# A change to a kernel

A Trainium2 kernel in raw Bass. Each change is traced through the code before it is run; then its result is given, and at the end why.

## The inputs

From the reference program:

~~~python
D_MODEL = 1024
BATCH = 1
SEQ = 256
DEPTH = 2
EPS = 1e-6
ROPE_THETA = 500000.0
Q_BLOCK = 128
D_FF = 2816
NEG_BIG = -1e30
FORCE_SCORE = 1e9
A_HEADS = 6
A_Q_RANK = 192
A_KV_RANK = 128
A_NOPE = 64
A_ROPE = 32
A_V = 64
B_HEADS = 6
B_KV_GROUPS = 2
B_HPG = B_HEADS // B_KV_GROUPS
B_DH = 64
B_ROT = B_DH // 4
CMP_LEN = 32
CMP_STRIDE = 16
SLC_LEN = 64
SLC_TOPN = 16
WINDOW = 512
C_HEADS = 4
C_DH = 32
C_ROT = C_DH // 4
MIX_WIDTH = A_HEADS * A_V + B_HEADS * B_DH + C_HEADS * 2 * C_DH
A_COLS = A_Q_RANK + A_KV_RANK + A_ROPE
B_COLS = B_HEADS * B_DH + 6 * B_KV_GROUPS * B_DH + 3 * B_HEADS
C_COLS = 3 * C_HEADS * 2 * C_DH
IN_COLS = A_COLS + B_COLS + C_COLS
DEPTH_2 = 1
D_MIX = 2 * D_MODEL
D_SSD = D_MIX // 2
D_SC = D_MIX - D_SSD
SSD_HEADDIM = 64
SSD_HEADS = D_SSD // SSD_HEADDIM
SSD_GROUPS = 4
SSD_HPG = SSD_HEADS // SSD_GROUPS
SSD_STATE = 128
SSD_CONV = 4
D_XBC = D_SSD + 2 * SSD_GROUPS * SSD_STATE
CHUNK = 128
SC_GROUPS = 16
SC_CONV = 3
N_META = 16
TOP_K = 2
def setup_inputs(seed=0):
    out = dict(first_inputs(seed))
    for name, value in second_inputs(seed + 1).items():
        if name != "x":
            out[name + "_2"] = value
    return out
def setup_inputs(seed=0):
    import zlib
    import numpy as np
    out = dict(_drawn_inputs(seed))
    spreads = {}
    factors = {'mla_q_norm': 6.252,
     'mla_kv_norm': 6.299,
     'nsa_pe_k': 5.56,
     'diff_sub_norm': 3.485,
     'ssd_conv_b_2': 2.965,
     'ssd_norm_2': 3.706,
     'sc_norm_2': 3.328,
     'norm_ffn_2': 3.145,
     'router_group_b_2': 4.363,
     'router_expert_b_2': 4.185,
     'norm_final_2': 2.833}
    for name, (base, spread) in spreads.items():
        noise = np.random.default_rng([zlib.crc32(name.encode()), seed]).standard_normal(out[name].shape)
        drawn = base * np.exp(spread * noise) if base else spread * noise
        out[name] = jnp.asarray(drawn.astype(out[name].dtype))
    for name, factor in factors.items():
        out[name] = (out[name] * factor).astype(out[name].dtype)
    return out
~~~

## The kernel

This version passes the check below. Parts that the changes do not touch are left out, as marked.

~~~python
from contextlib import ExitStack
import numpy as np
import concourse.bass as bass
from concourse import mybir
F32 = mybir.dt.float32
F32R = mybir.dt.float32r
BF16 = mybir.dt.bfloat16
I32 = mybir.dt.int32
ALU = mybir.AluOpType
ACT = mybir.ActivationFunctionType
AX = mybir.AxisListType.X
P = 128
D = 1024
# ... lines 14 to 16 left out
TT = T + META
FF = 2816
EPS = 1e-6
NEG = -1e30
UNIT = 2048
STEPS = FF // 256
# ... lines 23 to 39 left out
DE = 512
# ... lines 41 to 98 left out
        self.sem, self.names, self.next = sem, list(names), 0
# ... lines 100 to 103 left out
    def at(self, name, round_=0):
        return round_ * len(self.names) + (self.names.index(name) + 1)
def build(nc, a, out):
    ctx = ExitStack()
    with ctx:
        def sb(name, shape, dt=F32):
            return ctx.enter_context(nc.sbuf_tensor(name, shape, dt))
        def sem(name):
            return ctx.enter_context(nc.semaphore(name))
# ... lines 113 to 116 left out
        TMP = sb("TMP", [P, KT, TT])
        UH = sb("UH", [P, KT, TT], F32R)
        UL = sb("UL", [P, KT, TT], F32R)
        STD = sb("STD", [P, TT])
        RSTD = sb("RSTD", [P, TT])
        SG = sb("SG", [P, 2, TT])
        H = sb("H", [P, 2, TT])
        HH = sb("HH", [P, 2, TT], F32R)
        HL = sb("HL", [P, 2, TT], F32R)
        K = sb("K", [P, K_COLS])
        GC = sb("GC", [P, 96])
        CW = sb("CW", [P, 104])
        eps = sb("eps", [P, 1])
# ... lines 130 to 138 left out
        RSC = sb("RSC", [P, 2])
        MSS = sb("MSS", [P, 4])
        YS = sb("YS", [P, 2, 12])
# ... lines 142 to 147 left out
        psum = ctx.enter_context(nc.psum_tensor("psum", [P, 8, 512], F32))
        parts = {"one": arena, "two": arena, "moe": arena}
        def own(part, name, shape, dt=F32):
            size = 4
            for s in shape[1:]:
                size *= s
            if dt == BF16:
                size //= 2
            t = nc.alloc_sbuf_tensor_at(name, shape, dt, offset=parts[part])
            parts[part] += (size + 31) // 32 * 32
            return t
# ... lines 159 to 163 left out
        HH_LAST = nc.alloc_sbuf_tensor_at("HH_LAST", [P, 2, T], F32R, offset=PROJ_AT + 8 * T * 4)
        HL_LAST = nc.alloc_sbuf_tensor_at("HL_LAST", [P, 2, T], F32R, offset=PROJ_AT + 10 * T * 4)
# ... lines 166 to 190 left out
        MX = own("one", "MX", [P, 4, 3])
        SUMS = own("one", "SUMS", [P, HEADS, 2])
# ... lines 193 to 220 left out
        ZS = own("two", "ZS", [P, 2, D])
        UN_AT = parts["two"]
        XTOK = own("two", "XTOK", [P, D])
        XDT = own("two", "XDT", [P, D])
# ... lines 225 to 227 left out
        YTOK = own("two", "YTOK", [P, D])
        STATE = own("two", "STATE", [P, D])
        XDEC = own("two", "XDEC", [P, D])
# ... lines 231 to 236 left out
        DTX = own("two", "DTX", [P, 8, 48])
# ... lines 238 to 248 left out
        parts["moe"] = XS_AT
        RT = own("moe", "RT", [P, 2, 128])
        PX = own("moe", "PX", [P, 32])
        PLAN = own("moe", "PLAN", [P, 4], I32)
        POS0 = own("moe", "POS0", [P, 2])
        POSQ = own("moe", "POSQ", [P, 2])
        POSB = own("moe", "POSB", [P, T])
        SEL = own("moe", "SEL", [P, 2, P])
        SELT = own("moe", "SELT", [P, T], F32R)
        WSLOT = own("moe", "WSLOT", [P, 4])
        OH = own("moe", "OH", [P, 2, 4], BF16)
        SS = own("moe", "SS", [P, 2, 2])
# ... lines 261 to 266 stand in the diff
        assert parts["moe"] <= parts["two"]
        parts["moe"] = arena
        XTK = own("moe", "XTK", [P, 2, D])
        YTH = own("moe", "YTH", [P, D], F32R)
        YTL = own("moe", "YTL", [P, D], F32R)
        assert parts["moe"] <= YH_AT
        parts["moe"] = YH_AT
        high_x = high + [own("moe", "unit_high3", [P, UNIT], F32R)]
        low_x = low + [own("moe", "unit_low3", [P, UNIT], F32R)]
        assert parts["moe"] <= XS_AT
        OTOK = TMP[:, :, :].rearrange("p k t -> p (k t)")[:, 0:2 * D].rearrange("p (t d) -> p t d", t=2)
        unit_loaded = [sem(f"unit_loaded{i}") for i in range(3)]
        unit_high = sem("unit_high_ready")
        unit_low = sem("unit_low_ready")
        unit_used = sem("unit_used")
# ... lines 282 to 302 left out
        h_low = sem("mlp_h_low")
# ... lines 304 to 307 left out
        gains_in = sem("gain_rows_in")
        raw_loaded = [sem(f"expert_raw_loaded{i}") for i in range(8)]
        out_ready = sem("out_ready")
        out_done = sem("out_done")
# ... lines 312 to 318 left out
        def used(g, c):
            return 3 * g + (c + 4)
        def load(sp, g, c, *pieces):
            s = c % 3
            sp.wait_ge(unit_low, 3 * g + (c + 1))
            for dst, src in pieces:
                sp.dma_start(dst, src).then_inc(unit_loaded[s], 64 // len(pieces))
        def split_high(act, g, c, w=UNIT):
            s = c % 3
            act.wait_ge(unit_loaded[s], 64 * g + 64 * (c // 3 + 1))
            act.wait_ge(unit_used, 3 * g + (c + 1))
            act.activation(high[s][:, 0:w], raw[s][:, 0:w], ACT.Copy).then_inc(unit_high, 1)
        def split_low(dve, g, c, w=UNIT):
            s = c % 3
            dve.wait_ge(unit_high, 3 * g + (c + 1))
            dve.tensor_tensor(low[s][:, 0:w], raw[s][:, 0:w], high[s][:, 0:w].bitcast(F32),
                              ALU.subtract).then_inc(unit_low, 1)
        def unit_ready(pe, g, c):
            pe.wait_ge(unit_low, 3 * g + (c + 4))
# ... lines 338 to 356 left out
        def late_norm_act(act, i, gain, u=U1, unit=None):
# ... lines 358 to 364 left out
            for half in range(2):
                k = slice(4 * half, 4 * half + 4)
                act.activation(TMP[:, k, SEQ], X[:, k, SEQ], ACT.Square).then_inc(squares, 1)
        def late_std_act(act, i):
            act.wait_ge(stat, i + 1)
            act.activation(STD[:, SEQ], psum[:, 6, SEQ], ACT.Sqrt, scale=1.0 / D, bias=eps[:, :]).then_inc(std, 1)
# ... lines 371 to 383 left out
        def mlp_sp(sp, l, g, c0, wg, wu, wd, small=False):
# ... lines 385 to 405 left out
        def mlp_pe(pe, f, i, g, c0, u=U1):
            def projection(bank, g_, c, first, norm=False):
# ... lines 408 to 418 left out
                mm.then_inc(unit_used, 1)
            def down(g_, c, it, first, last=False):
                s = c % 3
                hh, hl = (HH_LAST, HL_LAST) if last else (HH, HL)
                unit_ready(pe, g_, c)
                pe.wait_ge(h_low, f * STEPS + it + 1)
                for d in range(KT):
                    for m in range(2):
                        w = slice(m * D + d * P, m * D + d * P + P)
                        mm = mm3(pe, psum[:, d // 2, (d % 2) * T:(d % 2 + 1) * T], high[s][:, w], low[s][:, w],
                                 hh[:, m, 0:T], hl[:, m, 0:T], start=(first and d % 2 == 0 and m == 0), stop=True)
                    if last and d % 2 and d < KT - 1:
                        mm.then_inc(bank_done, 1)
                mm.then_inc(unit_used, 1)
# ... lines 433 to 447 left out
        def mlp_act(act, f, i, g, c0, trig=False):
# ... lines 449 to 451 left out
            def high_step(it, dst=HH):
                act.wait_ge(h_ready, f * STEPS + it + 1)
                act.activation(dst[:, :, 0:T], H[:, :, 0:T], ACT.Copy).then_inc(h_high, 1)
# ... lines 455 to 463 left out
            if trig:
# ... lines 465 to 468 left out
                act.activation(COS[:, :, :], COS[:, :, :], ACT.Sin, scale=-1.0, bias=quarter[:, :]).then_inc(tables, 1)
            act.wait_ge(unit_used, used(g, c0 + 4))
            high_step(1)
            with act.Fori(2, STEPS - 1) as it:
# ... lines 473 to 476 left out
                act.wait_ge(unit_used, used(g + it, c0 + 1))
                high_step(it)
            last = STEPS - 1
# ... lines 480 to 484 left out
        def mlp_dve(dve, f, i, g, c0, vectors=False):
            def gate(g_, c, bank=G_BANK):
                dve.wait_ge(unit_used, used(g_, c))
                dve.tensor_tensor(SG[:, :, 0:T], two(psum[:, bank, :]), RSTD2, ALU.mult).then_inc(gate_scaled, 1)
            def product(g_, c, it, first=False, bank=U_BANK):
# ... lines 490 to 492 left out
                dve.wait_ge(unit_used, used(g_, c))
                if not first:
                    dve.wait_ge(h_low, f * STEPS + it)
                dve.tensor_tensor(H[:, :, 0:T], SG[:, :, 0:T], psum[:, bank, :].rearrange("p (m t) -> p m t", m=2),
                                  ALU.mult).then_inc(h_ready, 1)
            def low_step(it, hh=HH, hl=HL):
                dve.wait_ge(h_high, f * STEPS + it + 1)
                dve.tensor_tensor(hl[:, :, 0:T], H[:, :, 0:T], hh[:, :, 0:T].bitcast(F32), ALU.subtract)\
                   .then_inc(h_low, 1)
# ... lines 502 to 532 left out
            last = STEPS - 1
# ... lines 534 to 539 left out
        def mlp_residual(dve, f, g, c, i=None, gain=None):
            for j in range(4):
                if j < 3:
                    dve.wait_ge(bank_done, 3 * f + (j + 1))
                else:
                    dve.wait_ge(unit_used, used(g, c))
# ... lines 546 to 594 left out
        ROTS = [(slice(QB0, QB1 + 1), slice(0, 2), 1), (slice(QB2, KC + 1), slice(2, 4), 1),
# ... lines 596 to 603 left out
        OUT_WIDTH = [len(tiles) * D for tiles in OUT_TILES]
# ... lines 605 to 619 left out
        def small_loads(sp, l, group):
# ... lines 621 to 623 left out
            with nc.allow_non_contiguous_dma(reason="small vectors"):
# ... lines 625 to 644 left out
                first, last = ((0, 3), (3, 4), (4, 5), (5, len(transfers)))[group]
# ... lines 646 to 648 left out
        def mixer_sp(sp, l, g):
            rows = bass.ds(l * D, D)
            def cols(c, n):
# ... lines 652 to 703 left out
            for u, tiles in enumerate(OUT_TILES):
                c = C2 + u
                dst = raw[c % 3][:, 0:OUT_WIDTH[u]].rearrange("p (a d) -> p a d", d=D)
# ... lines 707 to 990 left out
        def mixer_act(act, l, g):
            def high_of(n):
                split_high(act, g, C1 + n, UNIT if n < PROJ_UNITS else OUT_WIDTH[n - PROJ_UNITS] if n < PROJ_UNITS + OUT_UNITS else UNIT)
            def weights(h):
                act.wait_ge(DM.sem, DM.at(f"m{h}", l))
                for t, (c0, c1) in enumerate(((0, P), (P, 3 * P))):
                    ins = act.activation(PROB[:, h % 4, c0:c1], PROB[:, h % 4, c0:c1], ACT.Exp, bias=MX[:, h % 4, t:t + 1],
                                         scale=-1.0, accum_out=SUMS[:, h, t:t + 1])
# ... lines 999 to 1002 left out
            def token_values(j, mark, col):
                act.wait_ge(unit_used, used(g, C1 + j))
                for t in range(2):
                    ins = act.activation(VB[:, t, col:col + 256], psum[:, PROJ_BANK[j], t * 256:t * 256 + 256], ACT.Copy,
                                         scale=RSC[:, t:t + 1])
# ... lines 1008 to 1127 left out
        def mixer_dve(dve, l, g, i):
# ... lines 1129 to 1141 left out
            def maxima(h):
# ... lines 1143 to 1145 left out
                for t, (c0, c1, m0) in enumerate(((0, P, K_MASK.start), (P, 3 * P, K_ZERO.start))):
                    ins = dve.tensor_tensor_reduce(out=PROB[:, h % 4, c0:c1], in0=psum[:, b, c0:c1], in1=K[:, m0:K_MASK.stop],
                                                   scale=-head_of(h)[4], scalar=3e38, op0=ALU.add, op1=ALU.min,
                                                   accum_out=MX[:, h % 4, t:t + 1])
# ... lines 1150 to 1390 left out
        def mixer_pool(pool, l):
            def cosines(n):
                src, dst, table = ROTS[n]
# ... lines 1394 to 1411 left out
        ZU, XU, SU, WU, EU = 0, 4, 12, 24, 32
# ... lines 1413 to 1425 left out
        EM = Marks(sem("hybrid_dve"), ["m_r", "wdt_l", "rs", "u0", "u1", "rs_t", "ul0", "ul1", "rstd0"]
                   + [x for j in range(8) for x in [f"x{j}"] + (["dt_raw", "dt_abs"] if j == 1 else []) + (["dt_r"] if j == 5 else [])]
                   + ["xdt0", "cums", "h0", "sc0", "state0", "xdt1", "h1", "mt10", "mt11", "mt12", "mt13", "sc1", "scn0", "sc_low0",
                      "yo1", "yd1", "yt1", "h2", "state1", "yn1", "xdt2", "sc2", "scn1", "sc_low1", "uly1", "h3", "mt20", "mt21", "mt22", "mt23",
                      "sc3", "yo2", "yd2", "yt2", "yz2", "scn2", "yn2", "sc_low2", "scn3", "sc_low3", "uly2"]
                   + ["ss_sum", "group", "position", "plan", "g_sub", "comb"])
        HM = Marks(sem("hybrid_pool"), ["res", "dt_s", "dA", "xdec0", "xdec1", "xd1", "sdec", "yz1", "xd2"])
        TOK_B = (4, 5)
        L_B = {1: (4, 5, 6, 4), 2: (7, 4, 5, 7)}
# ... lines 1435 to 1468 left out
        def hybrid_pe(pe):
            def z_unit(c):
# ... lines 1471 to 1473 left out
                for i in range(8):
                    n, kk = (i % 2, i // 2) if half == 0 else (i // 4, i % 4)
# ... lines 1476 to 1480 left out
                    dst = psum[:, 2 * half + n, :]
# ... lines 1482 to 1554 left out
            def decay_pairs(n, gq):
                for r in range(4):
                    dst = psum[:, L_B[n][gq], r * P:(r + 1) * P]
# ... lines 1558 to 1718 left out
        def hybrid_act(act):
# ... lines 1720 to 1754 left out
            for j in range(8):
                act.wait_ge(unit_used, used(G2, XU + j))
                for m in range(2):
                    ins = act.activation(XS[:, 2 * j + m, :], psum[:, bank_of(j) + m, 0:TT], ACT.Copy,
                                         scale=CW[:, 48 + 2 * j + m:49 + 2 * j + m])
# ... lines 1760 to 1781 left out
            def decay_exp(n, gq):
                act.wait_ge(QM.sem, QM.at(f"l{n}{gq}"))
                for r in range(4):
                    h = gq * 4 + r
                    ins = act.activation(MT[:, h, :], psum[:, L_B[n][gq], r * P:(r + 1) * P], ACT.Exp,
                                         bias=DTX[:, 3, n * 16 + h:n * 16 + h + 1])
                ins.then_inc(BM.sem, BM.inc(f"lt{n}{gq}"))
            def y_std(n):
# ... lines 1790 to 1793 left out
                for gq in range(4):
                    act.activation(XDT[:, gq * 256:gq * 256 + 256], YTOK[:, gq * 256:gq * 256 + 256], ACT.Square,
                                   accum_out=YS[:, n - 1, gq:gq + 1])
# ... lines 1797 to 1799 left out
            def y_high(n):
# ... lines 1801 to 1818 left out
            for i in range(12):
                j, kind = divmod(i, 3)
                c, pair = SU + i, 2 * (i % 2)
                if kind == 0:
# ... lines 1823 to 1827 left out
                    act.activation(SG[:, :, :], psum[:, pair:pair + 2, 0:TT], ACT.Copy).then_inc(BM.sem, BM.inc(f"gc{j}"))
# ... lines 1829 to 1870 left out
        def w_high(act, u):
# ... lines 1872 to 1874 left out
            act.wait_ge(unit_used, 3 * G2 + (c + 1))
# ... lines 1876 to 1879 left out
        def w_low(dve, u):
# ... lines 1881 to 1887 left out
            ins.then_inc(unit_low, 1)
        def hybrid_dve(dve):
            dve.memset(DTX[:, :, :], 0.0)
            dve.wait_ge(BM.sem, BM.at("m_std"))
            dve.reciprocal(MSS[0:META, 2:3], MSS[0:META, 1:2]).then_inc(EM.sem, EM.inc("m_r"))
            dve.wait_ge(BM.sem, BM.at("wdt_h"))
            dve.tensor_tensor(WDTL[:, :, :], WDT[:, :, :], WDTH[:, :, :].bitcast(F32), ALU.subtract).then_inc(EM.sem, EM.inc("wdt_l"))
            dve.wait_ge(BM.sem, BM.at("std"))
            dve.reciprocal(RSTD[:, SEQ], STD[:, SEQ]).then_inc(EM.sem, EM.inc("rs"))
# ... lines 1897 to 1910 left out
            for half in range(2):
                dve.wait_ge(BM.sem, BM.at(f"uh{half}"))
                k = slice(4 * half, 4 * half + 4)
                dve.tensor_tensor(UNL[:, k, :], UN[:, k, :], UNH[:, k, :].bitcast(F32), ALU.subtract).then_inc(EM.sem, EM.inc(f"ul{half}"))
            split_low(dve, G2, 4)
            dve.wait_ge(BM.sem, BM.at("std0"))
            dve.reciprocal(H[:, 0, 0:T], SG[:, 0, 0:T]).then_inc(EM.sem, EM.inc("rstd0"))
            split_low(dve, G2, 5)
            split_low(dve, G2, 6)
            for j in range(8):
# ... lines 1921 to 1941 left out
                if j == 5:
                    dve.wait_ge(HM.sem, HM.at("dt_s"))
                    dve.reciprocal(DTX[:, 4, :], DTX[:, 4, :]).then_inc(EM.sem, EM.inc("dt_r"))
# ... lines 1945 to 1992 left out
            def short_low(j):
                dve.wait_ge(BM.sem, BM.at(f"sch{j}"))
                k = slice(2 * j, 2 * j + 2)
                dve.tensor_tensor(YL[:, k, :], YSC[:, k, :], YH[:, k, :].bitcast(F32), ALU.subtract).then_inc(EM.sem, EM.inc(f"sc_low{j}"))
# ... lines 1997 to 2001 left out
            for i in range(12):
# ... lines 2003 to 2008 left out
                elif kind == 1:
# ... lines 2010 to 2012 left out
                    dve.wait_ge(unit_used, used(G2, c))
# ... lines 2014 to 2031 left out
                else:
                    if i == 8:
                        scaled_tokens(2)
                    dve.wait_ge(unit_used, used(G2, c))
# ... lines 2036 to 2087 left out
            for j in range(4):
                if j < 3:
                    dve.wait_ge(QM.sem, QM.at(f"out{j}"))
                else:
                    expert_low(dve, G2, 0)
                    dve.wait_ge(unit_used, used(G2, WU + 7))
# ... lines 2094 to 2151 left out
        GROUPS, PER_GROUP = 4, 4
        PASS_UNITS = 6 * PER_GROUP
        AHEAD = 5
        RAWS, SPLITS = 8, 4
        EB = 4 * STEPS
        h_trans = sem("expert_h_transposed")
        selected = sem("expert_selected")
        gathered = sem("expert_gathered")
        ug_high = sem("expert_ug_high")
        ug_low = sem("expert_ug_low")
        w_gathered = sem("expert_w_gathered")
        y_half = sem("expert_y_half_done")
        y_high = sem("expert_y_high")
        y_low = sem("expert_y_low")
# ... lines 2166 to 2171 stand in the diff
        h_flat = H[:, :, :].rearrange("p m t -> p (m t)")[:, 0:DE]
        sg_flat = SG[:, :, :].rearrange("p m t -> p (m t)")[:, 0:DE]
        hh4 = HH[:, :, :].rearrange("p m t -> p (m t)")[:, 0:DE].rearrange("p (m s) -> p m s", m=4)
        hl4 = HL[:, :, :].rearrange("p m t -> p (m t)")[:, 0:DE].rearrange("p (m s) -> p m s", m=4)
        def halves(ap):
            return ap.rearrange("p (b f) -> p b f", b=2)
        def last_h(j, more):
            return (hh4, hl4) if more or j < 3 else (UH[:, 0:4, 0:P], UL[:, 0:4, 0:P])
        def unit_of(j, kind, u):
            if kind < 2:
                return (4 if j else 0) + 6 * max(j - 1, 0) + 2 * kind + u
            return (8 + 6 * j if j < 3 else 22) + u
# ... lines 2184 to 2193 left out
        assert [unit_of(*x) for x in expert_order()] == list(range(PASS_UNITS))
        assert PASS_UNITS % RAWS == 0 and PASS_UNITS % SPLITS == 0
        def expert_high(act, q, g, e, free=None):
            act.wait_ge(raw_loaded[(e + 3) % RAWS], 48 * q + 16 * (e // RAWS + 1))
            act.wait_ge(unit_used, 3 * g + (EU + e) if free is None else free)
            act.activation(high_x[e % SPLITS][:, :], raw_x[(e + 3) % RAWS][:, :], ACT.Copy).then_inc(unit_high, 1)
        def expert_low(dve, g, e):
            dve.wait_ge(unit_high, 3 * g + (EU + e + 1))
            dve.tensor_tensor(low_x[e % SPLITS][:, :], raw_x[(e + 3) % RAWS][:, :], high_x[e % SPLITS][:, :].bitcast(F32),
                              ALU.subtract).then_inc(unit_low, 1)
        def expert_load(sp, group, j, kind, u):
            e = unit_of(j, kind, u)
            s = (e + 3) % RAWS
            if kind < 2:
                w = a[("expert_w_gate_2", "expert_w_up_2")[kind]]
                row = group * (PER_GROUP * D) + (j * D + u * 512)
                dst, src = raw_x[s][:, :].rearrange("p (k f) -> p k f", k=4), w[bass.ds(row, 512), :]
            else:
                row = group * (PER_GROUP * DE) + (j * DE + u * 256)
                dst, src = raw_x[s][:, :].rearrange("p (k f) -> p k f", k=2), a["expert_w_down_2"][bass.ds(row, 256), :]
            sp.dma_start(dst, src.rearrange("(k p) f -> p k f", p=P)).then_inc(raw_loaded[s], 16)
        def first_loads_sp(sp):
            sp.wait_ge(ssd_over, 1)
            sp.dma_start(GAINL[:, :], a["norm_final_2"].to_broadcast([P, D])).then_inc(gains_in, 16)
            for unit in list(expert_order())[0:5]:
                expert_load(sp, 0, *unit)
        def expert_sp(sp):
            order = list(expert_order())
            def load_some(q, group, units):
                g = G2 + q * (PASS_UNITS // 3)
                for unit in units:
                    sp.wait_ge(unit_low, 3 * g + (EU + unit_of(*unit) - RAWS + 4))
                    expert_load(sp, group, *unit)
            for e, c in ((5, EU - 2), (6, EU - 1), (7, EU - 1)):
                sp.wait_ge(unit_low, 3 * G2 + c + 4)
# ... lines 2229 to 2233 left out
            sp.wait_ge(EM.sem, EM.at("plan"))
# ... lines 2235 to 2259 left out
        def router_act(act):
# ... lines 2261 to 2271 left out
            act.activation(RS[:, 2:4], RS[:, 0:2], ACT.Sqrt, scale=1.0 / D, bias=eps[:, :]).then_inc(BM.sem, BM.inc("u_std"))
            act.activation(XTK[:, 0, 512:D], psum[:, 5, :], ACT.Copy).then_inc(BM.sem, BM.inc("xt1"))
# ... lines 2274 to 2280 left out
        def router_dve(dve):
# ... lines 2282 to 2292 left out
            dve.tensor_tensor(RS[:, 0:2], SS[:, :, 0], SS[:, :, 1], ALU.add).then_inc(EM.sem, EM.inc("ss_sum"))
# ... lines 2294 to 2337 left out
            dve.drain().then_inc(EM.sem, EM.inc("plan"))
# ... lines 2339 to 2347 left out
            dve.tensor_tensor(c(28, 32), c(56, 60), wide(60), ALU.subtract).then_inc(EM.sem, EM.inc("g_sub"))
# ... lines 2349 to 2379 left out
        def select(dve):
# ... lines 2381 to 2384 left out
            dve.tensor_scalar(POSQ[:, :], POSQ[:, :], float(P), None, ALU.subtract).then_inc(selected, 1)
# ... lines 2386 to 2411 left out
        def scatter_pe(pe, q):
            for half in range(2):
                pe.wait_ge(y_low, 2 * q + (half - 1))
                for n in range(2):
                    for part, y in enumerate((YTH, YTL)):
                        mm = pe.matmul(psum[:, SCATTER_B[n] + half, :], SELT[:, n * P:n * P + P], y[:, half * 512:half * 512 + 512],
                                       start=(part == 0), stop=(part == 1), skip_group_check=True)
                    mm.then_inc(scattered, 1)
        def add_dve(dve, q, n):
            dve.wait_ge(scattered, 4 * q + (n - 1))
            return dve.tensor_tensor(halves(XTK[:, n, :]), psum[:, SCATTER_B[n]:SCATTER_B[n] + 2, :], halves(XTK[:, n, :]), ALU.add)
        def expert_pe(pe):
            pe.wait_ge(EM.sem, EM.at("plan"))
            last = (GROUPS - 1) + pe.value_load(PLAN[0:1, 0:1], min_val=0, max_val=1)
# ... lines 2426 to 2430 left out
            def projection(bank, g, j, kind, q, first=False):
                for u in range(2):
# ... lines 2433 to 2438 left out
                    pe.wait_ge(unit_low, 3 * g + (EU + e + 4))
                    for kk in range(4):
# ... lines 2441 to 2444 left out
                        mm = pe.matmul(psum[:, bank, :], UH[:, k, 0:P], low_x[s][:, w], start=False, stop=(k == KT - 1))
                    mm.then_inc(unit_used, 1)
            def transposes(j, q):
                pe.wait_ge(h_ready, (4 * q + (EB + j)) + 1)
# ... lines 2449 to 2451 left out
            def down(g, j, q, more):
                pe.wait_ge(h_low, (4 * q + (EB + j)) + 1)
                hh, hl = last_h(j, more)
                for u in range(2):
                    if j == 2 and u == 1 and not more:
                        transposes(3, q)
                    e = unit_of(j, 2, u)
                    s = e % SPLITS
                    pe.wait_ge(unit_low, 3 * g + (EU + e + 4))
                    for half in range(2):
                        dst = psum[:, Y_B + half, :]
                        for kk in range(2):
                            m = 2 * u + kk
                            first, final = j == 0 and m == 0, j == 3 and m == 3
                            w = slice(kk * D + half * 512, kk * D + half * 512 + 512)
                            pe.matmul(dst, hh[:, m, :], high_x[s][:, w], start=first, stop=False, skip_group_check=True)
                            pe.matmul(dst, hl[:, m, :], high_x[s][:, w], start=False, stop=False, skip_group_check=True)
                            mm = pe.matmul(dst, hh[:, m, :], low_x[s][:, w], start=False, stop=final, skip_group_check=True)
                        if j == 3 and u == 1 and half == 0:
                            mm.then_inc(y_half, 1)
                    mm.then_inc(unit_used, 1)
            def one_pass(q, more, first=False):
# ... lines 2474 to 2476 left out
                if not first:
                    slot_weights()
                    scatter_pe(pe, q)
                for j in range(1, PER_GROUP):
                    pe.wait_ge(silu, 4 * q + (EB + j))
                    projection(G_B, g, j, 0, q, first)
                    transposes(j - 1, q)
                    projection(U_B, g, j, 1, q)
                    if j == 1 and not first:
                        pe.wait_ge(added, 2 * q)
                    down(g, j - 1, q, more)
# ... lines 2488 to 2499 stand in the diff
                act.activation(last_h(j, more)[0], psum[:, T_B, :].rearrange("p (m s) -> p m s", m=4), ACT.Copy).then_inc(h_high, 1)
            def silu_step(j, q, g):
                if j:
                    act.wait_ge(h_ready, 4 * q + (EB + j))
                act.wait_ge(unit_used, used(g, EU + unit_of(j, 0, 1)))
                act.activation(sg_flat, psum[:, G_B, :], ACT.Silu).then_inc(silu, 1)
            act.wait_ge(EM.sem, EM.at("plan"))
            last = (GROUPS - 1) + act.value_load(PLAN[0:1, 0:1], min_val=0, max_val=1)
            def one_pass(q, more, first=False):
                g = G2 + 8 * q
                act.activation(STD[:, 0:1], eps[:, :], ACT.Silu)
                silu_step(0, q, g)
                for j in range(1, PER_GROUP):
                    base = unit_of(j, 0, 0)
                    for d in range(1 if j == 1 else 0, 4):
                        expert_high(act, q, g, base + d)
                    high_step(j - 1, q, more)
                    silu_step(j, q, g)
                    for d in range(4, 6):
                        expert_high(act, q, g, base + d)
                for d in range(2):
                    expert_high(act, q, g, unit_of(3, 2, d))
                high_step(3, q, more)
                if more:
                    evacuate_act(act, q + 1)
                    for d in range(3):
# ... lines 2526 to 2533 stand in the diff
            one_pass(0, True, first=True)
# ... lines 2535 to 2546 stand in the diff
                hh, hl = last_h(j, more)
                dve.tensor_tensor(hl, psum[:, T_B, :].rearrange("p (m s) -> p m s", m=4), hh.bitcast(F32), ALU.subtract)\
                   .then_inc(h_low, 1)
            def product(g, j, q):
                dve.wait_ge(silu, (4 * q + (EB + j)) + 1)
# ... lines 2552 to 2557 stand in the diff
                expert_low(dve, g, 5)
                dve.wait_ge(w_gathered, q + 1)
                dve.tensor_copy(WSLOT[:, :], psum[:, W_B, 0:4])
                dve.drain()
                product(g, 0, q)
                for n in range(0 if first else 2):
                    add_dve(dve, q, n).then_inc(added, 1)
                for j in range(1, PER_GROUP):
                    base = unit_of(j, 0, 0)
# ... lines 2567 to 2572 left out
                    low_step(j - 1, q, more)
                    expert_low(dve, g, base + 4)
                    expert_low(dve, g, base + 5)
                    if j == 1 and more:
                        select(dve)
                    if j == 2:
                        dve.tensor_scalar(SELT[:, :], POSB[:, :], K[:, K_IOTAC], None, ALU.is_equal)
                        dve.drain()
                        dve.tensor_scalar(POSB[:, :], POSB[:, :], float(P), None, ALU.subtract)
                product(g, 3, q)
                expert_low(dve, g, unit_of(3, 2, 0))
                if more:
                    expert_low(dve, g, unit_of(3, 2, 1))
                low_step(3, q, more)
                if more:
                    evacuate_dve(dve, q + 1)
                    for d in range(3):
# ... lines 2590 to 2599 stand in the diff
            one_pass(0, True, first=True)
# ... lines 2601 to 2621 stand in the diff
        PI_2 = float(np.float32(round((TWO_PI - PI_1) * 2 ** 20) / 2 ** 20))
        PI_3 = TWO_PI - PI_1 - PI_2
        ROUND = 12582912.0
        GAINS = [("ffn1_norm", 16), ("mix_norm", 16), ("ffn2_norm", 16), ("final_norm", 8), ("norm_mix_2", 8),
                 ("norm_ffn_2", 8), ("ssd_norm_2", 8), ("sc_norm_2", 8)]
        TAPS = [("ssd_conv_w_2", 64), ("ssd_conv_b_2", 16), ("sc_conv_w_2", 24)]
        def start_sp(sp):
# ... lines 2629 to 2633 left out
        def start_small_sp(sp):
# ... lines 2635 to 2637 left out
            for n, name in enumerate(("dt_bias_2", "A_log_2", "D_skip_2")):
# ... lines 2639 to 2643 left out
        def start_pe_program(pe):
            pe.nop().then_inc(unit_used, 3)
# ... lines 2646 to 2657 left out
        def start_act_program(act):
# ... lines 2659 to 2669 left out
            for j in range(2):
                act.activation(X[:, 2 * j:2 * j + 2, SEQ], two(psum[:, 1 + j, :]), ACT.Copy).then_inc(x_ready, 1)
            split_high(act, 0, 0)
            for part in (slice(K_ID.stop, K_INV.start), slice(K_INV.stop, K_COLS)):
                act.dma_start(K[:, part], a["constants"][:, part]).then_inc(consts_in, 16)
            act.wait_ge(start_pe, 3)
            act.activation(GC[:, 0:88], psum[:, 0, 0:88], ACT.Copy)
            act.activation(CW[:, :], psum[:, 0, P:P + 104], ACT.Copy).then_inc(start_act, 1)
            act.drain()
        def start_dve_program(dve):
            dve.nop().then_inc(unit_low, 3)
# ... lines 2681 to 2697 left out
            dve.tensor_scalar(turns, turns, ROUND, None, ALU.subtract)
            dve.drain()
            for part in (PI_1, PI_2, PI_3):
                dve.scalar_tensor_tensor(out=ARG[:, :, :].rearrange("p n t -> p (n t)"), in0=turns.rearrange("p n t -> p (n t)"),
                                         scalar=-part, in1=(ang if part == PI_1 else ARG[:, :, :]).rearrange("p n t -> p (n t)"),
# ... lines 2703 to 2719 left out
        def _(sp):
            start_sp(sp)
            for l in range(LAYERS):
                g = l * LG
                mlp_sp(sp, l, g, 0, a["ffn1_wg"], a["ffn1_wu"], a["ffn1_wd"], small=True)
                mixer_sp(sp, l, g)
                mlp_sp(sp, l, g, C3, a["ffn2_wg"], a["ffn2_wu"], a["ffn2_wd"])
# ... lines 2727 to 2737 stand in the diff
            start_pe_program(pe)
            for l in range(LAYERS):
                g = l * LG
                mlp_pe(pe, 2 * l, 3 * l, g, 0)
                mixer_pe(pe, l, g, 3 * l + 1)
                mlp_pe(pe, 2 * l + 1, 3 * l + 2, g, C3, U2)
            hybrid_pe(pe)
# ... lines 2745 to 2783 left out
                split_low(dve, g, LAYER_UNITS + 1)
            hybrid_dve(dve)
            router_dve(dve)
            expert_dve(dve)
        @block.gpsimd
        def _(pool):
            pool.wait_ge(consts_in, 32)
# ... lines 2791 to 2796 stand in the diff
TILED = ("ffn1_norm", "mix_norm", "ffn2_norm", "norm_mix_2", "norm_ffn_2", "ssd_norm_2",
         "sc_norm_2", "ssd_conv_b_2", "final_norm")
def views(a):
    v = {}
    for name, ap in a.items():
        if name in STACKED:
# ... lines 2803 to 2818 left out
def kernel(**inputs):
# ... lines 2820 to 2829 left out
    out = nc.dram_tensor("out_0", (1, T, D), F32, kind="ExternalOutput").ap()
# ... lines 2831 to 2833 left out
~~~

## The check

Each version is built for the chip and then run in the instruction-level simulator with its race detector on. The run must end, and the outputs must be finite and agree with the reference within bounds. A version can fail by a data race, a semaphore race, a deadlock, NaN or inf, wrong values, a read of memory that it has not written, or a refusal by the build. The simulator fills memory that was never written with NaN and refuses most reads of bytes that still belong to an earlier tile.

## Change 1, to the kernel above

~~~diff
--- before.py
+++ after.py
@@ -261,6 +261,8 @@
         RS = own("moe", "RS", [P, 4])
         GAINL = own("moe", "GAINL", [P, D])
         WRG = own("moe", "WRG", [P, KT, 20])
+        SSF = own("moe", "SSF", [P, 2, 3])
+        SBF = own("moe", "SBF", [P, 2])
         assert parts["moe"] <= RAW_AT
         parts["moe"] = RAW_AT
         raw_x = raw + [own("moe", f"unit_raw{i}", [P, UNIT]) for i in range(3, 8)]
@@ -2166,6 +2168,15 @@
         scattered = sem("expert_scattered")
         added = sem("expert_added")
         final_sq = sem("final_squares")
+        final_part = sem("final_part_squares")
+        final_bias = sem("final_bias")
+        final_gain_0 = sem("final_gain_first_half")
+        final_gain_1 = sem("final_gain_second_half")
+        final_rstd = sem("final_rstd")
+        y_part = sem("expert_y_part_done")
+        second_out = sem("second_rows_out")
+        PIECES = ((0, 512), (512, 768), (768, D))
+        LAST_B = ((5, 6), (0, 1), (4, 7))
         G_B, U_B, Y_B, T_B, W_B = 0, 1, 2, 4, 7
         GATHER_B = (5, 6)
         SCATTER_B = (2, 5)
@@ -2488,12 +2499,45 @@
                 if more:
                     transposes(3, q)
                     gather_pe(pe, q + 1)
-                down(g, 3, q, more)
+                    down(g, 3, q, more)
+                else:
+                    last_down(g, q)
+            def last_down(g, q):
+                pe.wait_ge(h_low, (4 * q + (EB + 3)) + 1)
+                hh, hl = last_h(3, False)
+                def part(u, c0, c1):
+                    e = unit_of(3, 2, u)
+                    s = e % SPLITS
+                    pe.wait_ge(unit_low, 3 * g + (EU + e + 4))
+                    dst = psum[:, Y_B + c0 // 512, c0 % 512:c0 % 512 + c1 - c0]
+                    for kk in range(2):
+                        m = 2 * u + kk
+                        w = slice(kk * D + c0, kk * D + c1)
+                        pe.matmul(dst, hh[:, m, :], high_x[s][:, w], start=False, stop=False, skip_group_check=True)
+                        pe.matmul(dst, hl[:, m, :], high_x[s][:, w], start=False, stop=False, skip_group_check=True)
+                        mm = pe.matmul(dst, hh[:, m, :], low_x[s][:, w], start=False, stop=(m == 3), skip_group_check=True)
+                    return mm
+                def scatter(n_, y_count):
+                    c0, c1 = PIECES[n_]
+                    pe.wait_ge(y_low, 2 * q + y_count)
+                    for n in range(2):
+                        for k, y in enumerate((YTH, YTL)):
+                            mm = pe.matmul(psum[:, LAST_B[n_][n], 0:c1 - c0], SELT[:, n * P:n * P + P], y[:, c0:c1],
+                                           start=(k == 0), stop=(k == 1), skip_group_check=True)
+                        mm.then_inc(scattered, 1)
+                part(0, *PIECES[0])
+                part(0, *PIECES[1])
+                part(1, *PIECES[0]).then_inc(y_half, 1)
+                part(0, *PIECES[2]).then_inc(unit_used, 1)
+                part(1, *PIECES[1]).then_inc(y_part, 1)
+                scatter(0, 1)
+                part(1, *PIECES[2]).then_inc(unit_used, 1)
+                scatter(1, 2)
+                scatter(2, 3)
             one_pass(0, True, first=True)
             with pe.Fori(1, last) as q:
                 one_pass(q, True)
             one_pass(last, False)
-            scatter_pe(pe, last + 1)
         def expert_act(act):
             def high_step(j, q, more):
                 act.wait_ge(h_trans, 4 * q + (j + 1))
@@ -2526,8 +2570,15 @@
                         expert_high(act, q, g, PASS_UNITS + d)
                 act.wait_ge(y_half, q + 1)
                 act.activation(YTH[:, 0:512], psum[:, Y_B, :], ACT.Copy).then_inc(y_high, 1)
-                act.wait_ge(unit_used, used(g, EU + unit_of(3, 2, 1)))
-                act.activation(YTH[:, 512:D], psum[:, Y_B + 1, :], ACT.Copy).then_inc(y_high, 1)
+                if more:
+                    act.wait_ge(unit_used, used(g, EU + unit_of(3, 2, 1)))
+                    act.activation(YTH[:, 512:D], psum[:, Y_B + 1, :], ACT.Copy).then_inc(y_high, 1)
+                else:
+                    act.activation(STD[:, 0:1], eps[:, :], ACT.Sqrt, bias=eps[:, :])
+                    act.wait_ge(y_part, 1)
+                    act.activation(YTH[:, 512:768], psum[:, Y_B + 1, 0:256], ACT.Copy).then_inc(y_high, 1)
+                    act.wait_ge(unit_used, used(g, EU + unit_of(3, 2, 1)))
+                    act.activation(YTH[:, 768:D], psum[:, Y_B + 1, 256:512], ACT.Copy).then_inc(y_high, 1)
                 if more:
                     for d in range(3, AHEAD):
                         expert_high(act, q, g, PASS_UNITS + d)
@@ -2535,12 +2586,24 @@
             with act.Fori(1, last) as q:
                 one_pass(q, True)
             one_pass(last, False)
-            act.activation(STD[:, 0:1], eps[:, :], ACT.Sqrt, bias=eps[:, :])
+            for p_, (c0, c1) in enumerate(PIECES):
+                for n in range(2):
+                    act.wait_ge(added, 2 * last + (2 * p_ + n + 1))
+                    ins = act.activation(sg_flat[:, 0:c1 - c0], XTK[:, n, c0:c1], ACT.Square, accum_out=SSF[:, n, p_:p_ + 1])
+                    if p_ < 2:
+                        ins.then_inc(final_part, 1)
+            act.drain()
+            act.wait_ge(final_bias, 1)
             for n in range(2):
-                act.wait_ge(added, 2 * last + (n + 1))
-                act.activation(psum[:, 0:2, :], halves(XTK[:, n, :]), ACT.Square, accum_out=SS[:, n, 0:1])
-                act.drain()
-                act.activation(RS[:, 2 + n:3 + n], SS[:, n, 0:1], ACT.Sqrt, scale=1.0 / D, bias=eps[:, :]).then_inc(final_sq, 1)
+                ins = act.activation(RS[:, 2 + n:3 + n], SSF[:, n, 2:3], ACT.Sqrt, scale=1.0 / D, bias=SBF[:, n:n + 1])
+            ins.then_inc(final_sq, 1)
+            act.wait_ge(final_rstd, 1)
+            for half in range(2):
+                cols = slice(half * 512, half * 512 + 512)
+                act.wait_ge(final_gain_1 if half else final_gain_0, 1)
+                act.activation(OTOK[:, 1, cols], OTOK[:, 1, cols], ACT.Copy, scale=RS[:, 1:2]).then_inc(second_out, 1)
+                act.wait_ge(second_out, half + 1)
+                act.dma_start(out[P:2 * P, cols], OTOK[:, 1, cols]).then_inc(out_done, 16)
         def expert_dve(dve):
             def low_step(j, q, more):
                 dve.wait_ge(h_high, (4 * q + (EB + j)) + 1)
@@ -2552,6 +2615,11 @@
                 dve.wait_ge(unit_used, used(g, EU + unit_of(j, 1, 1)))
                 dve.scalar_tensor_tensor(out=h_flat, in0=sg_flat, scalar=WSLOT[:, j:j + 1], in1=psum[:, U_B, :],
                                          op0=ALU.mult, op1=ALU.mult).then_inc(h_ready, 1)
+            def last_add(q, p_):
+                c0, c1 = PIECES[p_]
+                for n in range(2):
+                    dve.wait_ge(scattered, 4 * q + (2 * p_ + n + 1))
+                    dve.tensor_tensor(XTK[:, n, c0:c1], psum[:, LAST_B[p_][n], 0:c1 - c0], XTK[:, n, c0:c1], ALU.add).then_inc(added, 1)
             last = (GROUPS - 1) + dve.value_load(PLAN[0:1, 0:1], min_val=0, max_val=1)
             def one_pass(q, more, first=False):
                 g = G2 + 8 * q
@@ -2590,10 +2658,12 @@
                         expert_low(dve, g, PASS_UNITS + d)
                 else:
                     expert_low(dve, g, unit_of(3, 2, 1))
-                for half in range(2):
-                    cols = slice(half * 512, half * 512 + 512)
-                    dve.wait_ge(y_high, 2 * q + (half + 1))
-                    dve.tensor_tensor(YTL[:, cols], psum[:, Y_B + half, :], YTH[:, cols].bitcast(F32), ALU.subtract).then_inc(y_low, 1)
+                for n, (c0, c1) in enumerate(((0, 512), (512, D)) if more else PIECES):
+                    dve.wait_ge(y_high, 2 * q + (n + 1))
+                    dve.tensor_tensor(YTL[:, c0:c1], psum[:, Y_B + c0 // 512, c0 % 512:c0 % 512 + c1 - c0], YTH[:, c0:c1].bitcast(F32),
+                                      ALU.subtract).then_inc(y_low, 1)
+                    if not more and n:
+                        last_add(q, n - 1)
                 if more:
                     for d in range(3, AHEAD):
                         expert_low(dve, g, PASS_UNITS + d)
@@ -2601,21 +2671,27 @@
             with dve.Fori(1, last) as q:
                 one_pass(q, True)
             one_pass(last, False)
-            for n in range(2):
-                for half in range(2):
-                    cols = slice(half * 512, half * 512 + 512)
-                    dve.wait_ge(scattered, 4 * last + (2 * half + n + 1))
-                    ins = dve.tensor_tensor(XTK[:, n, cols], psum[:, SCATTER_B[n] + half, :], XTK[:, n, cols], ALU.add)
-                ins.then_inc(added, 1)
+            last_add(last, 2)
             dve.wait_ge(gains_in, 16)
-            for n in range(2):
-                dve.wait_ge(final_sq, n + 1)
-                dve.reciprocal(RS[:, n:n + 1], RS[:, 2 + n:3 + n])
-                dve.drain()
-                for half in range(2):
-                    cols = slice(half * 512, half * 512 + 512)
-                    dve.scalar_tensor_tensor(out=OTOK[:, n, cols], in0=XTK[:, n, cols], scalar=RS[:, n:n + 1], in1=GAINL[:, cols],
-                                             op0=ALU.mult, op1=ALU.mult).then_inc(out_ready, 1)
+            dve.drain()
+            dve.tensor_tensor(OTOK[:, 1, 512:D], XTK[:, 1, 512:D], GAINL[:, 512:D], ALU.mult).then_inc(final_gain_1, 1)
+            dve.wait_ge(final_part, 4)
+            dve.tensor_tensor(SBF[:, :], SSF[:, :, 0], SSF[:, :, 1], ALU.add)
+            dve.drain()
+            dve.tensor_scalar(SBF[:, :], SBF[:, :], 1.0 / D, EPS, ALU.mult, ALU.add).then_inc(final_bias, 1)
+            dve.wait_ge(final_sq, 1)
+            dve.reciprocal(RS[:, 0:2], RS[:, 2:4]).then_inc(final_rstd, 1)
+            dve.drain()
+            for half in range(2):
+                cols = slice(half * 512, half * 512 + 512)
+                dve.scalar_tensor_tensor(out=OTOK[:, 0, cols], in0=XTK[:, 0, cols], scalar=RS[:, 0:1], in1=GAINL[:, cols],
+                                         op0=ALU.mult, op1=ALU.mult).then_inc(out_ready, 1)
+        def expert_pool(pool):
+            pool.wait_ge(EM.sem, EM.at("plan"))
+            last = (GROUPS - 1) + pool.value_load(PLAN[0:1, 0:1], min_val=0, max_val=1)
+            pool.wait_ge(gains_in, 16)
+            pool.wait_ge(added, 2 * last + 2)
+            pool.tensor_tensor(OTOK[:, 1, 0:512], XTK[:, 1, 0:512], GAINL[:, 0:512], ALU.mult).then_inc(final_gain_0, 1)
         POS_I = nc.alloc_sbuf_tensor_at("POS_I", [P, T], I32, offset=parts["one"])
         TWO_PI = 6.283185307179586
         PI_1 = 6.28125
@@ -2727,11 +2803,10 @@
             start_small_sp(sp)
             hybrid_sp(sp)
             expert_sp(sp)
-            for n in range(2):
-                for half in range(2):
-                    cols = slice(half * 512, half * 512 + 512)
-                    sp.wait_ge(out_ready, 2 * n + half + 1)
-                    sp.dma_start(out[n * P:n * P + P, cols], OTOK[:, n, cols]).then_inc(out_done, 16)
+            for half in range(2):
+                cols = slice(half * 512, half * 512 + 512)
+                sp.wait_ge(out_ready, half + 1)
+                sp.dma_start(out[0:P, cols], OTOK[:, 0, cols]).then_inc(out_done, 16)
             sp.wait_ge(out_done, 64)
         @block.tensor
         def _(pe):
@@ -2791,6 +2866,7 @@
             for l in range(LAYERS):
                 mixer_pool(pool, l)
             hybrid_pool(pool)
+            expert_pool(pool)
 STACKED = {"ffn1_wg": 0, "ffn1_wu": 0, "ffn1_wd": 0, "ffn2_wg": 0, "ffn2_wu": 0, "ffn2_wd": 0, "w_in": 0, "w_out": 0,
            "mla_w_uq": 0, "mla_w_ukv": 0, "nsa_phi_k1": 0, "nsa_phi_v1": 0, "nsa_phi_k2": 0, "nsa_phi_v2": 0,
            "w_in_2": 0, "w_out_2": 0, "router_group_w_2": 0, "router_expert_w_2": 0, "x": 0}
~~~

### Trace

1. The diff, hunk by hunk.
- Allocation: `SSF` [P,2,3] and `SBF` [P,2] join the "moe" part before `assert parts["moe"] <= RAW_AT`.
- Names: seven semaphores, `PIECES` (0:512, 512:768, 768:1024), `LAST_B` = banks (5,6), (0,1), (4,7).
- PE: the last pass uses `last_down`; the trailing `scatter_pe(pe, last + 1)` goes.
- ACT: three `YTH` copies in the last pass, an earlier Sqrt warm-up, six squares into `sg_flat`, a Sqrt with bias `SBF`, scaling of `OTOK[:, 1]` and two DMAs.
- DVE: `last_add`, three `YTL` subtractions, a new norm tail.
- Pool: `expert_pool` multiplies `OTOK[:, 1, 0:512]`.
- SP: stores rows 0:128 only; the wait for 64 stays.

2. Space. 24 and 8 bytes round to 32 each, so growth is 64 bytes. The layout total is not printed and an assert guards it; the growth is small.

3. Counts for `y_high` and `y_low`. Passes 0..last-1 give 2 each, so the last pass starts at 2*last. ACT adds three. DVE waits for `2 * q + (n + 1)`, giving +1, +2, +3. PE's `scatter(0, 1)`, `(1, 2)`, `(2, 3)` wait for `y_low` +1, +2, +3. These agree.

4. Counts for `scattered` and `added`. `scatter_pe(pe, q)` runs for q = 1..last, four increments each, so 4*last stands before the tail. Each new `scatter` increments inside `for n`, twice. `last_add` waits for 4*last + 2p + n + 1, that is +1..+6. `added` stands at 2*last after the `add_dve` calls; `last_add` takes it to +6, and ACT waits for +1..+6. Pool waits for +2, both adds of piece 0. The previous `pe.wait_ge(added, 2 * q)` at q = last is met by the pass's two adds. Agreement throughout.

5. Can the tail deadlock? PE: parts, `y_half`, unit 22 done, `y_part`, wait `y_low`+1. ACT copies piece 0 after `y_half`, and DVE subtracts. PE scatters piece 0, finishes unit 23, and waits for `y_low`+2. ACT's piece 1 copy needs only `y_part`; DVE subtracts it, then `last_add(q, 0)` needs scatters already issued. Piece 2 needs unit 23, which precedes `scatter(1, 2)`. `last_add(q, 1)` then waits for scatter 1, whose `y_low`+2 came earlier. No cycle.

6. Are the scatter banks free? Banks 5 and 6 held the earlier scatter, whose adds PE awaited through `added`. Bank 0 was read by the last `silu`, bank 1 by `product(g, 3, q)`; both precede `h_low` of j=3, which `last_down` awaits. Bank 4 was read by ACT and then DVE before that `h_low`. Bank 7 was copied to `WSLOT` before the first product. All six destinations are free.

7. Accumulation flags. In `last_down` every y matmul has `start=False`; `down(g, 0, ...)` started banks 2 and 3. Each piece covers m = 0,1 and then 2,3, with `stop=(m == 3)`. Each scatter group starts its own bank, and no two open groups share one. Sums are complete.

8. Now bank 3 itself (`Y_B + 1`). Pieces 1 and 2 both live there: columns 0:256 and 256:512. PE order is:
`part(1, *PIECES[1]).then_inc(y_part, 1)`
`scatter(0, 1)`
`part(1, *PIECES[2]).then_inc(unit_used, 1)`
ACT order is:
`act.wait_ge(y_part, 1)`
`act.activation(YTH[:, 512:768], psum[:, Y_B + 1, 0:256], ACT.Copy).then_inc(y_high, 1)`
The question is whether PE's write of bank 3 columns 256:512 can run while ACT reads columns 0:256. The only PE waits between are `y_low` +1 and `unit_low` of unit 23. `y_low`+1 comes from DVE's piece 0 subtraction, which depends on ACT's first copy, not its second. Nothing makes PE wait for `y_high`+2 or `y_low`+2 before `part(1, *PIECES[2])`; that wait stands one line later, in `scatter(1, 2)`.

9. Bytes are disjoint, so by address alone nothing conflicts. The Trainium skill's PSUM page states that two engines on one bank and quadrant at once collide whatever columns they touch, and asks for semaphores per bank. Both accesses cover all four quadrants of bank 3.

10. Do they meet in time? Take `y_half` as zero. ACT copies 512 columns, then issues the Sqrt warm-up, whose table load is about 1.3 µs before any drain, so its bank 3 read starts about 2 µs or later. DVE finishes piece 0 at roughly 1.3 µs; PE does four 512-column scatter matmuls, about 0.9 µs at bf16 pace, and starts writing bank 3 near 2.3 µs for six matmuls. The windows are close to overlapping, and DVE's own bank 3 read follows ACT's, against the same write. No semaphore separates them on any schedule.

11. A second pair in the bank: ACT's copy of `psum[:, Y_B + 1, 256:512]` waits for `unit_used` only, while DVE reads `psum[:, 3, 0:256]` after `y_high`+2. ACT does not wait for that DVE read. Read against read also counts as a collision by the same page. The replaced code had DVE follow ACT within each bank and PE finished with the y sums in bank 3 before either.

12. Squares. `sg_flat` was last read by `product(3)` on DVE, before the `added` increments ACT awaits. The six squares overwrite scratch on one in-order queue, and nobody reads it. `SSF` columns 0 and 1 reach DVE through `final_part` = 4; column 2 is followed by `act.drain()`.

13. Norm values. `SBF` = (ss0 + ss1)/D + EPS, with a drain between the two DVE ops; Sqrt(ss2/D + SBF) is the right value. `final_sq` rises on n=1, after n=0 on the same queue. The reciprocal covers both columns and `final_rstd` releases ACT.

14. Output. Pool reads `XTK[:, 1, 0:512]` after both piece 0 adds, and later adds touch other columns. Its operands are all SBUF, legal for Pool. ACT waits for `final_gain_0` or `final_gain_1` before each in-place scale, and `second_out` before each DMA. SP gives 32 and ACT gives 32, so 64 is met. `OTOK` is `TMP`; its users in omitted router lines cannot be checked, but the first write comes after the last pass's first adds.

15. Weighing. Counts, values and liveness close. The one open finding is bank 3, shared without order by PE writes and ACT/DVE reads, and by ACT against DVE. If the checker judges PSUM only by bytes, the version would get through. As the check names bank conflicts, the forecast is a race on bank 3, met first between `part(1, *PIECES[2])` and the reads of piece 1.

Verdict before the run: it fails with a data race (chance of passing: 36 in 100).

### Result

The version failed with a data race.

~~~text
PsumBankConflict: PSUM bank conflict (core 0): PE WRITE(psum) and the earlier Activation READ(psum) both use PSUM bank 3, partitions 0-31, and nothing orders them: the earlier instruction is Activation instruction #916 and engine PE is only synchronized with Activation instructions through #914.
Prior Instruction I-10164 : ACT Activation wait:S[expert_y_part_done]>=1 out=[dt.float32r@YTH_129_set+512:[[1024, 128], [1, 256]]] in=[dt.float32@psum_set+1536:[[4096, 128], [1, 256]], 0, 1, 0] func=ActivationFunctionType.Copy  update:S[expert_y_high]++1
Current Instruction I-8420 :  PE Matmult wait:S[unit_low_ready]>=R[PE_tmp_8391] out=[dt.float32@psum_set+1792:[[4096, 128], [1, 256]]] in=[dt.float32r@unit_high3_131_set+768:[[2048, 128], [1, 256]], dt.float32r@UH_set+544:[[2176, 128], [1, 128]]] start_tensor_calc=False stop_tensor_calc=False tile_size=(128, 128) tile_position=(0, 0) 
~~~

## Trying a fix

Step 8 found it. The earlier ACT read at `psum_set+1536` is the piece 1 copy behind `expert_y_part_done`; the PE write at `psum_set+1792` belongs to `part(1, *PIECES[2])`. PE knows ACT only through #914, not #916. Step 11's ACT/DVE pair needs the same order.

~~~diff
--- before.py
+++ after.py
@@ -2532,4 +2532,5 @@
                 part(1, *PIECES[1]).then_inc(y_part, 1)
                 scatter(0, 1)
+                pe.wait_ge(y_low, 2 * q + 2)
                 part(1, *PIECES[2]).then_inc(unit_used, 1)
                 scatter(1, 2)
~~~

`y_low` at `2 * q + 2` follows DVE's piece 1 subtraction, itself after ACT's copy, so PE writes bank 3 after both reads. ACT's last copy waits for that write through `unit_used`, ordering it after DVE's read too. No cycle arises: piece 1 needs only `y_part`, and `last_add(q, 0)` needs `scatter(0, 1)`, already issued. The remaining risk is a hidden fault in the new tail, especially reuse of bytes whose earlier users are left out. Chance of passing: 85 in 100.

The patched version failed with a data race.

~~~text
RaceCondition: Single-core race (core 0)
WRITE(SG) without proper synchronization with prior op WRITE(SG) which is Activation instruction #918, but this WRITE is only synchronized with Activation instructions through #916.
Prior Instruction I-10175 : ACT Activation wait:S[expert_added]>=R[Activation_tmp_10172] out=[dt.float32@SG_set:[[544, 128], [1, 512]], dt.float32@SSF_121_set:[[6, 128], [1, 1]]] in=[dt.float32@XTK_128_set:[[2048, 128], [1, 512]], 0, 1, 0] func=ActivationFunctionType.Square  update:S[final_part_squares]++1
Current Instruction I-10179 : ACT Activation wait:S[expert_added]>=R[Activation_tmp_10176] out=[dt.float32@SG_set:[[544, 128], [1, 512]], dt.float32@SSF_121_set+3:[[6, 128], [1, 1]]] in=[dt.float32@XTK_128_set+1024:[[2048, 128], [1, 512]], 0, 1, 0] func=ActivationFunctionType.Square  update:S[final_part_squares]++1
~~~

### A second try, on top of the first

The run shows that the bank 3 fault is gone and that another one, which it hid, now shows. Both instructions are ACT squares: the earlier, #918, writes `SG` and `SSF` column 0 from `XTK` row block 0. The current one writes the same 512 columns of `SG` and `SSF+3` from `XTK+1024`, row block 1, and is synchronized only through #916. The change set this off with six squares into one `sg_flat`; step 12 took queue order for enough. The `added` counts come from DVE, whose adds wait for PE and not for a square, so they order nothing here. As long as all six write the one `sg_flat`, each square has to wait for the one before. An `act.drain()` at the loop head covers all six; separate outputs would need 2048 columns, and `SG` has 544.

~~~diff
--- before.py
+++ after.py
@@ -2590,4 +2590,5 @@
             for p_, (c0, c1) in enumerate(PIECES):
                 for n in range(2):
+                    act.drain()
                     act.wait_ge(added, 2 * last + (2 * p_ + n + 1))
                     ins = act.activation(sg_flat[:, 0:c1 - c0], XTK[:, n, c0:c1], ACT.Square, accum_out=SSF[:, n, p_:p_ + 1])
~~~

The drain makes each square finish before the next overwrites `sg_flat`, and the drain already after the loop covers the sixth. No count and no byte of space changes, and a drain waits only for ACT's own earlier work, so no deadlock arises. The other printed reuses in the tail have a drain or a semaphore: `SBF`, `SSF`, `RS`, `OTOK` and `XTK`. A hidden race of `OTOK` or `SSF` with left-out users of those bytes remains possible. Chance of passing: 87 in 100.

The patched version passed the check.

The patched version passed, so both orders satisfy the checker; it was not run on a chip. The wait on `y_low` cures the bank fault, which a chip could meet. The drain orders writes of scratch that no printed line reads, so there it only quiets the check: no value used by a printed line depends on it. The drain before the first square is more than the reuse of `sg_flat` needs, since there are five overwrites. Given up is the overlap of the last six matmuls of piece 2 with the piece 1 reads, which was the bank fault itself. Issuing `scatter(1, 2)` before `part(1, *PIECES[2])` would supply the same bank order.

## Why change 1 failed

Ordering between two engines in PSUM goes by bank and quadrant, not by bytes, as the first message and the PSUM page show. Before the change, PE had finished with the y sums in the whole of bank 3 before ACT's copy, and DVE followed ACT.

The second rule, from the second message: for the race detector, a place in one queue does not by itself order two writes of the same bytes of SBUF. An `act.drain()` stood between the two old squares.

A chip would be harmed if the bank accesses overlap: the page gives `PSUM_COLLISION`, status 1004 and mostly wrong data for the reader. No run shows whether they overlap in time.

The trace in hindsight. Step 8 decided the first failure, with step 9 supplying the bank rule. One premise is false: step 15 says that the check names bank conflicts, but the check as printed names a data race and not a bank conflict; the rule came from the page in step 9, and the forecast stands on that. Recounted: `scattered` stands at 4*last and `added` at 2*last before the tail, each then rises by 6, and `part(1, *PIECES[2])` has six matmuls.

Step 12 is wrong where it lets one in-order queue stand for order between the squares; the first try's run showed a race there. So bank 3 was not "the one open finding" of step 15. Step 15 is also wrong that the version would get through a checker that judges PSUM only by bytes, since the race between the squares lies in `SG`, which is in SBUF. That nobody reads the scratch is true in the printed lines, but did not satisfy the checker.

The timing in step 10 is a guess: the pace of float32r matmuls is not printed, and the verdict did not need it. Step 14 leaves earlier users of `TMP` open; the patched version passed with the same `OTOK` lines, and no race was reported there.

Step 11's second pair, ACT reading columns 256:512 against DVE reading 0:256, was never reported. In the patched version PE waits for DVE's piece 1 subtraction before its last write to the bank, and ACT's last copy waits for that write.

To carry over. When a change splits the evacuation of one PSUM bank into column pieces, check that every TensorE write to the bank is ordered against every read of it, and that reads by different engines are ordered against each other, whatever columns they touch, wherever the accesses share a 32-partition quadrant. When it also turns scratch in SBUF into a buffer that several instructions of one engine overwrite, check for a drain or a semaphore between the writes, since the race detector asks for that order even if nobody reads them.
